# Transformer block with mLSTM, differential attention, memory attention and gated feed-forward

A Trainium2 kernel in Tile, and a series of changes to it. Each change is traced through the code, then its result is given.

The kernel runs one block over 512 prompt rows and 32 sample rows: an mLSTM, differential attention over a paged cache, memory attention, and a gated feed-forward part with a convolution. Prompt activations and weights are split into high and low F32R parts for the TensorEngine, and gemmA and gemmB multiply them in three passes; in gemmA and the down projection the sample rows go through sample_mm, while gemmB takes them with the prompt rows. Weights come from a planned list: pump emits a load into a wp tile of tag W while fewer than nslots (at first four) fetched or waiting tiles are unreturned, and W.free lets the next load be emitted. Generators in Fill and pipe interleave projections with the mLSTM steps. The tile framework generates every semaphore and passes a slot on only when the earlier tile's last accessor is done.

## The inputs

The reference program's inputs, by name, type and shape:

~~~text
x_prompt: float32 [1, 512, 1024]
x_sample: float32 [8, 4, 1024]
cache_dk: float32 [1, 20, 128, 4, 128]
cache_dv: float32 [1, 20, 128, 4, 128]
cache_mem_k: float32 [1, 8, 256, 4, 256]
cache_mem_v: float32 [1, 8, 256, 4, 256]
state_ml_C: float32 [1, 8, 4, 128, 128]
state_ml_n: float32 [1, 8, 4, 128]
state_ml_m: float32 [1, 8, 4]
state_conv: float32 [1, 8, 2, 5504]
page_table: int32 [8, 2]
mem_prompt: float32 [1, 256, 1024]
g_mix_pre: float32 [1, 1024]
g_mix_post: float32 [1, 1024]
w_in: float32 [1, 1024, 3592]
b_if: float32 [1, 8]
g_ml_head: float32 [1, 4, 128]
da_lambda: float32 [1, 4, 64]
g_da_head: float32 [1, 4, 128]
w_out: float32 [1, 1024, 1024]
g_mem_pre: float32 [1, 1024]
g_mem_post: float32 [1, 1024]
g_mem_src: float32 [1, 1024]
w_mq: float32 [1, 1024, 1024]
w_mk: float32 [1, 1024, 1024]
w_mv: float32 [1, 1024, 1024]
w_mo: float32 [1, 1024, 1024]
g_ffn_pre: float32 [1, 1024]
g_ffn_post: float32 [1, 1024]
w_up: float32 [1, 1024, 5504]
w_dw: float32 [1, 3, 5504]
b_dw: float32 [1, 5504]
w_down: float32 [1, 2752, 1024]
~~~

## The kernel

This version passes the check below. Parts that the changes do not touch are left out, as marked.

~~~python
from contextlib import ExitStack
import concourse.bass as bass
import concourse.tile as tile
from concourse import mybir
from concourse._compat import with_exitstack
F32 = mybir.dt.float32
F32R = mybir.dt.float32r
BF16 = mybir.dt.bfloat16
I32 = mybir.dt.int32
AF = mybir.ActivationFunctionType
ALU = mybir.AluOpType
AX = mybir.AxisListType
P = 128
DM = 1024
SEQ = 512
NB = 8
TS = 4
NS = NB * TS
ROWS = SEQ + NS
H = 4
MLW = 512
DFF = 2752
EPS = 1e-6
DMA_SCRATCH = 1024
ML_COLS = 4 * MLW + 8
NKT = 22
LAM_INIT = 0.2
NEG = -1.0e30
CONST_COLS = {}
# ... lines 30 to 34 left out
CONST_W = _off
MASK0, MASK_W = CONST_COLS["cmask"][0], 288
HALF = ((0, 256), (256, ROWS))
class Weights:
    def __init__(self, nslots):
        self.plan, self.tiles, self.used, self.freed, self.nslots = [], [], 0, 0, nslots
    def add(self, emit):
        self.plan.append(emit)
    def get(self):
        i = self.used
        self.used += 1
        self.pump()
        while len(self.tiles) <= i:
            self.tiles.append(self.plan[len(self.tiles)]())
        return self.tiles[i]
    def free(self, n=1):
        self.freed += n
        self.pump()
    def pump(self):
        while len(self.tiles) < len(self.plan) and len(self.tiles) < self.freed + self.nslots:
            if self.plan[len(self.tiles)] is None:
                break
            self.tiles.append(self.plan[len(self.tiles)]())
@with_exitstack
def kernel_body(ctx: ExitStack, tc: tile.TileContext, I, O):
    nc = tc.nc
    MUL, ADD, SUB, MAX, MIN = ALU.mult, ALU.add, ALU.subtract, ALU.max, ALU.min
    NSLOT = 4
    NWARM = 9
    GQ, SQ = nc.sync, nc.scalar
    TB, TORD = 2, [4, 0, 1, 2, 3]
    HORD, HSTEPS = [0, 1, 2, 3, 4], (1, 4, 7, 10, 13)
    MIDK, LR, LP, POS = 4, 0, 1, (0, 2)
    ACTROWS, POOLQ = True, (True, True)
    KSTEPS, VLOADS, NMID, VSTEPS = (3, 7, 11, 15), (13, 15), 3, (0, 1, 3, 5, 6, 7)
    cst = ctx.enter_context(tc.tile_pool(name="cst", bufs=1))
    sp = ctx.enter_context(tc.tile_pool(name="sp", bufs=11))
    wp = ctx.enter_context(tc.tile_pool(name="wp", bufs=NSLOT))
    stg = ctx.enter_context(tc.tile_pool(name="stg", bufs=6))
    npool = ctx.enter_context(tc.tile_pool(name="npool", bufs=5))
    t2p = ctx.enter_context(tc.tile_pool(name="t2p", bufs=8))
    zp = ctx.enter_context(tc.tile_pool(name="zp", bufs=3))
    sm = ctx.enter_context(tc.tile_pool(name="sm", bufs=4))
    psm = ctx.enter_context(tc.tile_pool(name="psm", bufs=5, space=bass.MemoryType.PSUM))
    psa = ctx.enter_context(tc.tile_pool(name="psa", bufs=3, space=bass.MemoryType.PSUM))
    dram = ctx.enter_context(tc.tile_pool(name="dram", bufs=1, space=bass.MemoryType.DRAM))
    def S(shape, dt, name):
        return sp.tile(list(shape), dt, name=name, tag="S")
    def N(name, w=1024):
        return npool.tile([P, 1032], F32, name=name, tag="N")[:, :w]
    def T2(shape, name, dt=F32):
        return t2p.tile(list(shape), dt, name=name, tag="T2")
    def Z(name):
        return zp.tile([P, 512], F32, name=name, tag="Z")
    def at(name="at"):
        return psa.tile([P, 512], F32, name=name, tag="at")
    def mmp(name="mm"):
        return psm.tile([P, 512], F32, name=name, tag="mm")
    def small(w, name, p=P):
        return sm.tile([p, w], F32, name=name, tag=name)
    def view(t, off, dims, p=None):
        a = t.ap[0]
        return bass.AP(t.tensor, t.offset + off, [(a[0], a[1] if p is None else p)] + [tuple(d) for d in dims])
    def v2(t, b):
        return t.rearrange("p (a b) -> p a b", b=b)
    mm = nc.tensor.matmul
    tr = nc.tensor.transpose
    VTT = nc.vector.tensor_tensor
    VTS = nc.vector.tensor_scalar
    STT = nc.vector.scalar_tensor_tensor
    VRED = nc.vector.tensor_reduce
    VCP = nc.vector.tensor_copy
    GTT = nc.gpsimd.tensor_tensor
    ACT = nc.scalar.activation
    dma = nc.sync.dma_start
    def f32(ap):
        return ap.bitcast(F32)
    def split(hi, lo, src, eng=None):
        nc.scalar.copy(out=hi, in_=src)
        (eng or nc.vector).tensor_tensor(out=lo, in0=src, in1=f32(hi), op=SUB)
    def rows(b):
        return (b * P, P) if b < 4 else (SEQ, NS)
    cpk = cst.tile([P, MASK0], F32, name="cpk")
    def con(n, p=P):
        o, w = CONST_COLS[n]
        return cpk[:p, o:o + w]
    ident = con("ident")
    gnames = ["g_mem_src", "g_mix_pre", "g_mem_pre", "g_ffn_pre"]
    gT = cst.tile([P, 40], F32, name="gT")
# ... lines 124 to 132 left out
    def gains(j0, j1, grow):
        c0, n = 8 * j0, 8 * (j1 - j0)
        gps = at("gps")
        tr(gps[:, :n], grow, ident[:n, :n])
        VCP(out=gT[:, c0:c0 + n], in_=gps[:, :n])
    xms = [N("xm") for _ in range(2)]
    def mem_in(b):
        dma(out=xms[b], in_=I["mem_prompt"][0, b * P:(b + 1) * P, :])
# ... lines 141 to 143 left out
    warm = cst.tile([P, 512], BF16, name="warm")
# ... lines 145 to 149 left out
    mhalf = cst.tile([P, 4], F32, name="mhalf")
    nc.gpsimd.memset(mhalf, -0.5)
    mrs = cst.tile([P, 2], F32, name="mrs")
    ACT(out=mrs, in_=mhalf[:, 0:2], func=AF.Square)
    cb = cst.tile([P, 4, P], BF16, name="cb")
    identb, cmaskb, maskTb, maskSb = cb[:, 0, :], cb[:, 1, :], cb[:, 2, :], cb[:NS, 3, :NS]
    def gcol(n, k0, k1):
        j = gnames.index(n)
        return gT[:, 8 * j + k0:8 * j + k1]
    W = Weights(NSLOT)
    def stage():
        return stg.tile([P, 1024], F32, name="wst", tag="st")
    def slot_tile():
        return wp.tile([P, 2, 1024], F32R, name="wslot", tag="W")
    def split_w(sv, st, share):
# ... lines 165 to 169 left out
        for e, c in ((nc.vector, slice(0, m)), (nc.gpsimd, slice(m, 2 * m))):
            e.tensor_tensor(out=sv[:, 1, c], in0=st[:, c], in1=f32(sv[:, 0, c]), op=SUB)
    def slotA(w, k0, n0, nrow=256, share=False):
        def emit():
            st, s = v2(stage(), 512), slot_tile()
# ... lines 175 to 184 left out
        W.add(emit)
    def slotsA(w, n0, share=False):
        for k in range(0, 8, 2):
            slotA(w, k, n0, share=share)
    def slotB(w, ranges, share=False):
        def emit():
            st, s = v2(stage(), P), slot_tile()
# ... lines 192 to 199 left out
    class XT:
        def __init__(self, name, cols=ROWS, sample=True):
            self.t = [[None, None], [None, None]]
            self.name, self.cols = name, cols
            self.s = sm.tile([P, 8, NS], F32, name="xts", tag="xts", bufs=2) if sample else None
# ... lines 205 to 213 left out
        def hi(self, k, c0, c1):
            return self.t[0][k // 4][:, k % 4, c0:c1]
        def lo(self, k, c0, c1):
            return self.t[1][k // 4][:, k % 4, c0:c1]
        def sam(self, k):
            return self.s[:, k, :]
# ... lines 220 to 228 left out
    def rstd(ss, n, w, dim, name="rs"):
        r = small(w, name)
        nc.gpsimd.tensor_scalar(out=r[:n], in0=ss, scalar1=1.0 / dim, scalar2=EPS, op0=MUL, op1=ADD)
        GTT(out=r[:n], in0=r[:n], in1=mhalf[:n, :w], op=ALU.pow)
        return r[:n]
    def sumsq(x, n, junk, name="ssq"):
        ss = small(1, name)
        ACT(out=junk, in_=x, func=AF.Square, accum_out=ss[:n])
        return ss[:n]
    def norm_rows(x, n, act=False):
        h = N("hN")[:n]
        rs = rstd(sumsq(x, n, h), n, 1, DM)
# ... lines 241 to 244 left out
        return h
    def norm_turn(h, n, gname, xt, c0, pool=(True, False)):
        tmps = []
        for q in range(2):
# ... lines 249 to 257 left out
    def norm_T(x, n, gname, xt, c0):
        norm_turn(norm_rows(x, n), n, gname, xt, c0)
    allb = [0, 1, 2, 3, 4]
    class Fill:
        def __init__(self):
            self.q = []
        def add(self, *gens):
            self.q.extend(gens)
        def run(self, amount=1e9):
            while amount > 0 and self.q:
                try:
                    amount -= next(self.q[0])
                except StopIteration:
                    self.q.pop(0)
    F = Fill()
    def run(gen):
        for _ in gen:
            pass
    def pipe(n, *stages):
        for t in range(n + len(stages) - 1):
            for s in reversed(range(len(stages))):
                if 0 <= t - s < n:
                    stages[s](t - s)
            yield
    def sample_mm(ps, xs, w, start, stop):
        for kk, x in enumerate(xs):
            n = x.shape[0]
            for e in range(2):
                g = NS * (2 * kk + e)
                mm(ps[g:g + NS, :256], lhsT=x, rhs=w[:n, kk, 256 * e:256 * e + 256], start=start, stop=stop)
    def sample_sum(ps, dst):
        for e in range(2):
            c = slice(256 * e, 256 * e + 256)
            nc.scalar.copy(out=dst[:, c], in_=ps[NS * e:NS * e + NS, :256])
            VTT(out=dst[:, c], in0=ps[64 + NS * e:64 + NS * e + NS, :256], in1=dst[:, c], op=ADD)
    def gemmA(xt, nk, blocks, evac, block_major=False, before=None, mid=None, late=False):
        ps = {}
        def one(b, k, s):
            if b == 4:
                if k % 2 == 0:
                    sample_mm(ps[b], [xt.sam(k), xt.sam(k + 1)], s[1], k == 0, k == nk - 2)
                return
            s, kk = s[0], k % 2
            c0, n = rows(b)
            mm(ps[b], lhsT=xt.hi(k, c0, c0 + n), rhs=s[:, 0, kk, :], start=(k == 0), stop=False)
            mm(ps[b], lhsT=xt.hi(k, c0, c0 + n), rhs=s[:, 1, kk, :], start=False, stop=False)
            mm(ps[b], lhsT=xt.lo(k, c0, c0 + n), rhs=s[:, 0, kk, :], start=False, stop=(k == nk - 1))
        if block_major:
            slots = [W.get() for _ in range((nk + 1) // 2)]
            for b in blocks:
                if before:
                    before(b)
                ps[b] = mmp()
                for k in range(nk):
                    if k == MIDK and mid:
                        mid()
                    one(b, k, slots[k // 2])
                    if b == blocks[-1] and k % 2 == 1:
                        W.free()
                evac(b, ps[b])
                yield 5.1
        else:
            for b in blocks:
                ps[b] = mmp()
            behind = []
            for k in range(nk):
                if k % 2 == 0:
                    s = W.get()
                    if 4 in blocks:
                        behind.append((k, s))
                        if not late:
                            one(4, *behind.pop(0))
                for b in blocks:
                    if b < 4:
                        one(b, k, s)
                if k % 2 == 1:
                    if len(behind) > 1:
                        one(4, *behind.pop(0))
                    if not late or k > 1:
                        W.free()
                yield sum(0.64 if b < 4 else 0.43 for b in blocks)
            for k, s in behind:
                one(4, k, s)
                W.free()
            for b in blocks:
                evac(b, ps[b])
            yield 0
    def gemmB(xt, evacs, half_first=False):
        if half_first:
            slots = [W.get() for _ in evacs]
            for i, (c0, c1) in enumerate(HALF):
                for s, ev in zip(slots, evacs):
                    ps = mmp()[:, :c1 - c0]
                    for k in range(8):
                        for j, (l, x) in enumerate(((0, xt.hi), (0, xt.lo), (1, xt.hi))):
                            mm(ps, lhsT=s[:, l, k, :], rhs=x(k, c0, c1), start=(k == 0 and j == 0), stop=(k == 7 and j == 2))
                    if i == 1:
                        W.free()
                    ev(i, c0, c1, ps)
                    yield 2.6
            return
        for ev in evacs:
            s = W.get()
            ps = [mmp()[:, :c1 - c0] for c0, c1 in HALF]
            for k in range(8):
                for j, (l, x) in enumerate(((0, xt.hi), (0, xt.lo), (1, xt.hi))):
                    for i, (c0, c1) in enumerate(HALF):
                        mm(ps[i], lhsT=s[:, l, k, :], rhs=x(k, c0, c1), start=(k == 0 and j == 0), stop=(k == 7 and j == 2))
                if k % 2 == 1 and k < 7:
                    yield 1.36
            W.free()
            for i, (c0, c1) in enumerate(HALF):
                ev(i, c0, c1, ps[i])
            yield 1.36
# ... lines 372 to 394 left out
    mem_d = dram.tile([P, 8, 256], F32, name="mem_d")
    mk_d = dram.tile([P, 8, 256], F32, name="mk_d")
    mv_d = dram.tile([256, DM], F32, name="mv_d")
# ... lines 398 to 437 left out
    def x_in(b):
        return I["x_prompt"][0, b * P:(b + 1) * P, :] if b < 4 else I["x_sample"].rearrange("b t d -> (b t) d")
    hT = XT("hT")
    xbs = {}
    def h_in(b):
        xbs[b] = N("xb")[:rows(b)[1]]
        dma(out=xbs[b], in_=x_in(b))
    HB = HORD
# ... lines 446 to 448 left out
    h_in(HB[1])
    for i, _ in enumerate(mem_k()):
        if i in HSTEPS:
            j = HSTEPS.index(i)
            norm_T(xbs[HB[j]], rows(HB[j])[1], "g_mix_pre", hT, rows(HB[j])[0])
            if j + 2 < 5:
                h_in(HB[j + 2])
    for b in range(2):
        for q, t in enumerate(kept[b]):
            nc.scalar.dma_start(out=mem_d[:, 4 * q:4 * q + 4, b * P:b * P + P], in_=t)
    masks = T2([P, MASK_W], "masks")
    SQ.dma_start(out=masks, in_=I["consts"][:, MASK0:])
    nc.gpsimd.tensor_copy(out=identb, in_=ident)
    nc.gpsimd.tensor_copy(out=cb[:, 1:3, :], in_=v2(masks[:, :2 * P], P))
    nc.gpsimd.tensor_copy(out=maskSb, in_=masks[:NS, 2 * P:])
    tb = cst.tile([P, 1028], F32, name="tb", tag="gb")
    oneh = v2(tb[:H, 0:512], P)
    vNs = v2(tb[:NS, 512:1028], 129)
    ta = cst.tile([P, 2, 512], F32, name="ta", tag="xs")
    dvS, kNs = ta[:NS, 0, :], ta[:NS, 1, :]
    vS = cst.tile([P, H, P], F32R, name="vS")
    kS = cst.tile([P, H, P], F32R, name="kS")
    VCP(out=oneh, in_=ident[:H, :H].unsqueeze(2).broadcast_to([H, H, P]))
    lrow = T2([1, 256], "lrow")
    SQ.dma_start(out=lrow, in_=I["da_lambda"].rearrange("o a b -> o (a b)"))
# ... lines 474 to 476 left out
    ls = cst.tile([1, 4], F32, name="ls")
    VRED(out=ls[:, 0:2], in_=lpr, axis=AX.X, op=ADD)
    ACT(out=ls[:, 0:2], in_=ls[:, 0:2], func=AF.Exp)
    VTT(out=ls[:, 2:3], in0=ls[:, 1:2], in1=ls[:, 0:1], op=SUB)
    VTS(out=ls[:, 3:4], in0=ls[:, 2:3], scalar1=LAM_INIT, scalar2=None, op0=SUB)
    nlam = cst.tile([P, 1], F32, name="nlam")
    nc.gpsimd.partition_broadcast(nlam, ls[:, 3:4], channels=P)
    ptab = cst.tile([1, 16], I32, name="ptab")
    SQ.dma_start(out=ptab, in_=I["page_table"].rearrange("(o b) g -> o (b g)", o=1))
    wg = cst.tile([P, 8, 8], F32, name="wg")
    SQ.dma_start(out=wg, in_=w_in[:, 4 * MLW:4 * MLW + 8].rearrange("(k p) n -> p k n", p=P))
    bif = cst.tile([64, 1], F32, name="bif")
    nc.vector.memset(bif, 0.0)
    for j in range(2):
        SQ.dma_start(out=bif[32 * j:32 * j + 4, :], in_=I["b_if"][0, 4 * j:4 * j + 4].unsqueeze(1))
    m0 = cst.tile([H, NB], F32, name="m0")
    SQ.dma_start(out=m0, in_=I["state_ml_m"][0].rearrange("b h -> h b"))
    kT = S([P, H, ROWS], F32, "kT")
    qT = S([P, H, ROWS], F32, "qT")
    vN = S([P, 4, H, 129], F32, "vN")
    def ev_k(h):
        def ev(i, c0, c1, ps):
            nc.scalar.mul(out=kT[:, h, c0:c1], in_=ps, mul=P ** -0.5)
        return ev
    def ev_T(dst, h):
        def ev(i, c0, c1, ps):
            nc.scalar.copy(out=dst[:, h, c0:c1], in_=ps)
        return ev
# ... lines 505 to 512 left out
    for c0, c1 in HALF:
        n = c1 - c0
        ps = mmp()
        for k in range(8):
            mm(ps[:, :n], lhsT=wgr[:, k, :], rhs=hT.hi(k, c0, c1), start=(k == 0), stop=False)
            mm(ps[:, :n], lhsT=wgr[:, k, :], rhs=hT.lo(k, c0, c1), start=False, stop=(k == 7))
        t = T2([64, n], "gt")
        ACT(out=t, in_=ps[64:128, :n], func=AF.Identity, bias=bif)
        VTT(out=ig[:, c0:c1], in0=ps[0:H, :n], in1=t[0:H], op=ADD)
        VTT(out=fg[:, c0:c1], in0=ps[32:32 + H, :n], in1=t[32:32 + H], op=ADD)
    tg = T2([H, ROWS], "tg")
    ACT(out=tg, in_=fg, func=AF.Abs)
    ACT(out=tg, in_=tg, func=AF.Exp, scale=-1.0)
    ACT(out=tg, in_=tg, func=AF.Ln, bias=1.0)
    lf = fg
    STT(out=lf, in0=fg, scalar=0.0, in1=tg, op0=MIN, op1=SUB)
    seg = T2([H, ROWS], "seg")
    nc.gpsimd.memset(seg, 1.0)
    nc.gpsimd.memset(seg[:, 0:SEQ].rearrange("p (c s) -> p c s", s=P)[:, :, 0:1], 0.0)
    nc.gpsimd.memset(v2(seg[:, SEQ:], TS)[:, :, 0:1], 0.0)
    Bc = T2([H, ROWS], "Bc")
    nc.vector.tensor_tensor_scan(out=Bc, data0=seg, data1=lf, initial=0.0, op0=MUL, op1=ADD)
    RR = T2([P, ROWS], "RR")
# ... lines 536 to 540 left out
    VTT(out=s_ig, in0=s_ig, in1=t8, op=MAX)
    nc.vector.memset(v2(lf[:, SEQ:], TS)[:, :, 0:1], NEG)
    Mx = seg
    nc.vector.tensor_tensor_scan(out=Mx, data0=lf, data1=ig, initial=0.0, op0=ADD, op1=MAX)
    E1 = T2([H, ROWS], "E1")
    VTT(out=E1, in0=Bc, in1=Mx, op=SUB)
    ACT(out=RR[64:64 + H], in_=Mx, func=AF.Exp, scale=-1.0)
    dma(out=O["p_ml_m"][0].rearrange("o h -> h o"), in_=Mx[:, SEQ - 1:SEQ])
    dma(out=O["s_ml_m"][0].rearrange("b h -> h b"), in_=v2(Mx[:, SEQ:], TS)[:, :, TS - 1])
    WI = Bc
    VCP(out=WI[:, 0:P], in_=E1[:, 0:P])
    VTT(out=v2(WI[:, P:SEQ], P), in0=v2(E1[:, P:SEQ], P),
        in1=v2(Mx[:, 0:SEQ - P], P)[:, :, P - 1:P].broadcast_to([H, 3, P]), op=ADD)
    VTT(out=v2(WI[:, SEQ:], TS), in0=v2(E1[:, SEQ:], TS), in1=m0.unsqueeze(2).broadcast_to([H, NB, TS]), op=ADD)
    ACT(out=WI, in_=WI, func=AF.Exp)
    VCP(out=RR[32:32 + H], in_=WI)
    VTT(out=v2(tg[:, :SEQ], P), in0=v2(RR[0:H, :SEQ], P), in1=v2(E1[:, :SEQ], P)[:, :, P - 1:P].broadcast_to([H, 4, P]), op=ADD)
    VTT(out=v2(tg[:, SEQ:], TS), in0=v2(RR[0:H, SEQ:], TS), in1=v2(E1[:, SEQ:], TS)[:, :, TS - 1:TS].broadcast_to([H, NB, TS]), op=ADD)
    ACT(out=RR[96:96 + H], in_=tg, func=AF.Exp)
    run(gemmB(hT, [ev_T(qT, h) for h in range(H)]))
    gt4 = cst.tile([P, 5, 4, H], F32, name="gt4")
    ps = at("gtp")
# ... lines 563 to 568 left out
    gq = cst.tile([P, 16], F32, name="gq")
# ... lines 570 to 573 left out
    for h in range(H):
        mm(dps[:, 12 * h:12 * h + 4], lhsT=oneh[:, h, :], rhs=v2(WI[:, :SEQ], P)[:, :, P - 1], start=True, stop=True)
        mm(dps[:, 12 * h + 4:12 * h + 12], lhsT=oneh[:, h, :], rhs=v2(WI[:, SEQ:], TS)[:, :, TS - 1], start=True, stop=True)
    dec = cst.tile([P, H, 12], F32, name="dec")
    VCP(out=dec, in_=dps[:, :48].rearrange("p (h c) -> p h c", c=12))
# ... lines 579 to 595 left out
    def rope(z, n, b):
        zz = v2(z, 64)
        def tab(name):
            o, _ = CONST_COLS[name]
            return cpk[:n, o + 8 * b:o + 8 * b + 8].unsqueeze(1).broadcast_to([n, 8, 8])
# ... lines 601 to 606 left out
        VTT(out=zz[:, :, 0:16], in0=t[:, 0], in1=t[:, 1], op=ADD)
    def to_T(z, n, c0, dst, scale):
        ps = at("tpz")
        pv = v2(ps, P)[:, :, :n]
# ... lines 611 to 614 left out
        else:
            VTS(out=dst[:, :, c0:c0 + n], in0=pv, scalar1=scale, scalar2=None, op0=MUL)
    def ev_dk(b, ps):
        c0, n = rows(b)
# ... lines 619 to 632 left out
    def ev_dv(b, ps):
# ... lines 634 to 637 left out
        else:
            evac_rows(b, ps, dvS)
            dma(out=O["s_dv"][0].rearrange("b t h d -> (b t) (h d)"), in_=dvS)
    soT = S([P, H, ROWS], F32, "soT")
    F.add(gemmA(hT, 8, allb, ev_dk), gemmA(hT, 8, allb, ev_dq), gemmA(hT, 8, allb, ev_dv),
          gemmB(hT, [ev_T(soT, h) for h in range(H)]))
    def ml_scores(b):
        c0, n = rows(b)
        dv = v2(at("mld"), P)[:, :, :n]
        for h in range(H):
            mm(dv[:n, h, :], lhsT=oneh[:, h, :n], rhs=E1[:, c0:c0 + n], start=True, stop=False)
            mm(dv[:n, h, :], lhsT=identb[:n, :n], rhs=maskTb if b < 4 else maskSb, start=False, stop=True)
        dm = T2([n, H, n], "mlD")
        for h in range(H):
            ACT(out=dm[:, h, :], in_=dv[:n, h, :], func=AF.Exp, bias=gt4[:n, b, 0, h:h + 1])
        sv = v2(at("mls"), P)[:, :, :n]
        for h in range(H):
            mm(sv[:n, h, :], lhsT=kT[:, h, c0:c0 + n], rhs=qT[:, h, c0:c0 + n], start=True, stop=True)
        VTT(out=dm, in0=sv[:n], in1=dm, op=MUL)
        return dm
    def ml_norm(b, num, den, dst):
# ... lines 659 to 662 left out
        nc.vector.reciprocal(out=r, in_=r)
        ACT(out=dst, in_=num, func=AF.Square)
        ss = small(H, "mlss")[:n]
        VRED(out=ss, in_=dst, axis=AX.X, op=ADD)
# ... lines 667 to 669 left out
        VTT(out=r, in0=r, in1=rs, op=MUL)
        VTT(out=dst, in0=num, in1=r.unsqueeze(2).broadcast_to([n, H, P]), op=MUL)
    mlh, Cs, dms, wks = {}, {}, {}, {}
    def ml_own(b):
        c0 = b * P
# ... lines 675 to 678 left out
        wks[b] = T2([P, H, P], "wk")
        VTT(out=wks[b], in0=v2(pk, P), in1=gt4[:, b, 3].unsqueeze(2).broadcast_to([P, H, P]), op=MUL)
        F.run(6)
    def ml_state(b):
        if b % 2 == 0:
# ... lines 684 to 701 left out
    def ml_rows(b):
        c0 = b * P
        num = T2([P, H, 129], "num")
        for hp in range(2):
            if b > 0:
                pi = at("mli")
                for j in range(2):
                    h = 2 * hp + j
                    mm(pi[:, 129 * j:129 * j + 129], lhsT=qT[:, h, c0:c0 + P], rhs=Cs[b - 1][:, h, :], start=True, stop=True)
                for j in range(2):
                    h = 2 * hp + j
                    nc.scalar.mul(out=num[:, h], in_=pi[:, 129 * j:129 * j + 129], mul=gt4[:, b, 1, h:h + 1])
            pn = at("mln")
            for j in range(2):
                h = 2 * hp + j
                mm(pn[:, 129 * j:129 * j + 129], lhsT=dms[b][:, h, :], rhs=vN[:, b, h, :], start=True, stop=True)
            nv = num[:, 2 * hp:2 * hp + 2]
            if b > 0:
                VTT(out=nv, in0=v2(pn[:, :258], 129), in1=nv, op=ADD)
            else:
                VCP(out=nv, in_=v2(pn[:, :258], 129))
        ml_norm(b, num[:, :, 0:P], num[:, :, P], mlh[b])
        F.run(3)
    run(pipe(4, ml_own, ml_state, ml_rows))
    C = Cs[3]
    dma(out=O["p_ml_C"][0, 0].rearrange("h d e -> d h e"), in_=C[:, :, 0:P])
    nst = cst.tile([P, H], F32, name="nst")
    VCP(out=nst, in_=C[:, :, P])
    ps = at("npt")
    tr(ps[:H, :P], nst, ident)
    nrow = T2([H, P], "nrow")
    VCP(out=nrow, in_=ps[:H, :P])
    dma(out=O["p_ml_n"][0, 0], in_=nrow)
    sm_t = ml_scores(4)
    pk = at("mlks")
    for h in range(H):
        tr(pk[:NS, h * P:(h + 1) * P], kT[:, h, SEQ:], ident)
    VTT(out=v2(kNs, P), in0=v2(pk[:NS], P), in1=gt4[:NS, 4, 3].unsqueeze(2).broadcast_to([NS, H, P]), op=MUL)
    nc.scalar.copy(out=kS[0:NS], in_=v2(kNs, P))
    nc.scalar.copy(out=kS[NS:2 * NS], in_=v2(kNs, P))
    for g in (2, 3):
        VTT(out=kS[g * NS:g * NS + NS], in0=v2(kNs, P), in1=f32(kS[0:NS]), op=SUB)
    F.run(4)
    qzm = N("qzm")
    nc.gpsimd.memset(qzm, 0.0)
# ... lines 747 to 752 left out
    nT = cst.tile([P, H, NB], F32, name="nT")
    VCP(out=nT, in_=ps[:, :NS].rearrange("p (b h) -> p h b", h=H))
    pd = at("mldn")
    for h in range(H):
        mm(pd[:, 8 * h:8 * h + 8], lhsT=kNs[:, h * P:(h + 1) * P], rhs=con("dmask", NS), start=True, stop=True)
    pg = at("mlg")
    for h in range(H):
        hr = slice(NS * h, NS * h + NS)
        mm(pg[hr, 4:12], lhsT=qT[:, h, SEQ:], rhs=nT[:, h, :], start=True, stop=True)
        mm(pg[hr, 12:13], lhsT=sm_t[:, h, :], rhs=vNs[:, h, P:P + 1], start=True, stop=True)
    VTT(out=gq[:, 4:12], in0=pg[:, 4:12], in1=con("selX"), op=MUL)
    VCP(out=gq[:, 12:13], in_=pg[:, 12:13])
    den = gq[:, 13:14]
    VRED(out=den, in_=gq[:, 4:12], axis=AX.X, op=ADD)
    STT(out=den, in0=den, scalar=gq[:, 1:2], in1=gq[:, 12:13], op0=MUL, op1=ADD)
    nTn = cst.tile([P, NB, H], F32, name="nTn")
    nv = nTn.rearrange("p b h -> p h b")
    VTT(out=nv, in0=nT, in1=dec[:, :, 4:12], op=MUL)
    VTT(out=nv, in0=nv, in1=v2(pd[:, 0:32], NB), op=ADD)
    ps = at("nTt")
    tr(ps[:NS, :P], nTn.rearrange("p b h -> p (b h)"), ident)
    nrow1 = T2([NS, P], "nrow1")
    VCP(out=nrow1, in_=ps[:NS, :P])
    dma(out=O["s_ml_n"][0].rearrange("b h d -> (b h) d"), in_=nrow1)
    pi = at("mlsi")
    csts, vzs = {}, {}
    def mls_values(i):
        g, h = i // H, i % H
        vzs[i] = T2([P, 4, P], "vz", F32R)
        GTT(out=vzs[i], in0=f32(vS[:, h, :]).unsqueeze(1).broadcast_to([P, 4, P]),
            in1=con("selX")[:, 4 * g:4 * g + 4].unsqueeze(2).broadcast_to([P, 4, P]), op=MUL)
    def mls_load(g, h):
        csts[g, h] = T2([P, 4, P], "Cs")
        dma(out=csts[g, h], in_=I["state_ml_C"][0, 4 * g:4 * g + 4, h].rearrange("b d e -> d b e"))
    def mls_update(i):
        g, h = i // H, i % H
        cs_t = csts[g, h]
        if h == 0:
            for b in range(4):
                for k in range(H):
                    mm(pi[NS * k:NS * k + NS, 0:P], lhsT=qzm[:, 256 * k + (4 * g + b) * NS:256 * k + (4 * g + b + 1) * NS],
                       rhs=csts[g, k][:, b, :], start=(g + b == 0), stop=(g == 1 and b == 3))
        pu = at("mlus")
        mm(pu, lhsT=kS[:, h, :], rhs=vzs[i], start=True, stop=True)
        for b in range(4):
            STT(out=cs_t[:, b, :], in0=cs_t[:, b, :], scalar=dec[:, h, 4 + 4 * g + b:5 + 4 * g + b], in1=pu[:, b * P:(b + 1) * P],
                op0=MUL, op1=ADD)
        dma(out=O["s_ml_C"][0, 4 * g:4 * g + 4, h].rearrange("b d e -> d b e"), in_=cs_t)
        if g == 0:
            mls_load(1, h)
        F.run(2.5)
    for h in range(H):
        mls_load(0, h)
    run(pipe(2 * H, mls_values, mls_update))
    pn = at("mlsn")
    for h in range(H):
        mm(pn[NS * h:NS * h + NS, 0:P], lhsT=sm_t[:, h, :], rhs=vNs[:, h, 0:P], start=True, stop=True)
    num = T2([P, 2, P], "numS")
    nc.scalar.copy(out=num[:, 0], in_=pn[:, 0:P])
    STT(out=num[:, 0], in0=pi[:, 0:P], scalar=gq[:, 1:2], in1=num[:, 0], op0=MUL, op1=ADD)
# ... lines 813 to 815 left out
    nc.vector.reciprocal(out=r, in_=r)
    ACT(out=num[:, 1], in_=num[:, 0], func=AF.Square, accum_out=ss)
    VTT(out=ss, in0=ss, in1=r, op=MUL)
    VTT(out=ss, in0=ss, in1=r, op=MUL)
    rs = rstd(ss, P, 1, P, "mlrs")
    VTT(out=r, in0=r, in1=rs, op=MUL)
    hs_t = cst.tile([P, P], F32, name="mlhs")
    VTS(out=hs_t, in0=num[:, 0], scalar1=r, scalar2=None, op0=MUL)
    mixT = XT("mixT")
    def out_gate():
        for h in range(H):
            ACT(out=soT[:, h], in_=soT[:, h], func=AF.Sigmoid)
            nc.gpsimd.tensor_scalar(out=soT[:, h], in0=soT[:, h], scalar1=gT[:, 32 + h:33 + h], scalar2=1.0, op0=MUL, op1=MUL)
        yield 0
# ... lines 830 to 843 left out
    csz = cst.tile([P, NB, NS], F32, name="csz")
    nc.gpsimd.memset(csz, 0.0)
    def sample_exp(sall, b, ps, nm, su):
        VRED(out=nm[:, b:b + 1], in_=ps, axis=AX.X, op=MAX, negate=True)
        ACT(out=sall[:, b, :], in_=ps, func=AF.Exp, bias=nm[:, b:b + 1], accum_out=su[:, b:b + 1])
    def sample_softmax(sall, su, coef, sel, oname):
        cf = small(NB, "scf")
        nc.vector.reciprocal(out=cf, in_=su)
        if coef is not None:
            VTS(out=cf, in0=cf, scalar1=coef, scalar2=None, op0=MUL)
        VTT(out=cf, in0=cf, in1=sel, op=MUL)
        VTT(out=view(csz, 0, [(64, NB // 2), (48, 2), (1, 16)]),
            in0=con("comb").unsqueeze(1).unsqueeze(1).broadcast_to([P, NB // 2, 2, 16]),
            in1=cf.rearrange("p (i e) -> p i e", e=2).unsqueeze(3).broadcast_to([P, NB // 2, 2, 16]), op=MUL)
        az = S([P, 2, H, NB * NS], F32, oname + "z")
        nc.gpsimd.memset(az, 0.0)
        w = sall.shape[2]
        pa = at("spa")
        for e in range(2):
            for i in range(NB // 2):
                mm(pa[NS * i:NS * i + NS, :w], lhsT=csz[:, 2 * i + e, :], rhs=sall[:, 2 * i + e, :], start=(e == 0), stop=(e == 1))
        a = Z("spc")[:, :w]
        nc.scalar.copy(out=a, in_=pa[:, :w])
        pT = at("spt")
        for g in range(2):
            tr(pT[:, g * P:(g + 1) * P], a[:, g * P:(g + 1) * P], ident)
        for g in range(2):
            src = pT[:, g * 128:(g + 1) * 128].rearrange("p (b h t) -> p h b t", b=NB, h=H)
            for h in range(H):
                nc.scalar.copy(out=view(az, g * 1024 + h * 256, [(36, NB), (1, TS)]), in_=src[:, h])
        return a, [az[:, 0], az[:, 1]]
    def gather(name, b, g, out):
        v = nc.sync.value_load(ptab[0:1, 2 * b + g:2 * b + g + 1], min_val=0, max_val=I[name].shape[1] - 1)
        dma(out=out, in_=I[name][0, bass.ds(v, 1)].rearrange("n s h d -> (n s) (h d)"))
# ... lines 878 to 890 left out
    xd = [dram.tile([ROWS, DM], F32, name=f"x_d{i}") for i in range(2)]
    def gbc(name):
        g = cst.tile([P, 1028], F32, name="gb", tag="gb")
        dma(out=g[:, :DM], in_=I[name][0].partition_broadcast(P))
        return g[:, :DM]
    def proj_add(xt, gname, src, gname2, dst, order=None, scale=None):
        g = gbc(gname)
        y0, s0, xb, pend, ready, target = {}, {}, {}, [], [], []
        def ssq(b, y, nm):
            n = rows(b)[1]
            ss = sm.tile([P, 1], F32, name=nm, tag=nm, bufs=6)
# ... lines 902 to 912 left out
        def before(b):
            n = rows(b)[1]
            xb[b] = N("xb")[:n]
            dma(out=xb[b], in_=src(b))
# ... lines 917 to 934 left out
        def rows_of(x, n, c0):
# ... lines 936 to 939 left out
            rs = sm.tile([P, 1], F32, name="rsd", tag="rsd", bufs=5)
            VCP(out=rs[:n], in_=rstd(sumsq(x, n, N("hN")[:n]), n, 1, DM))
            scale[1].append((rs[:n], c0, n))
        def mid():
            if len(pend) > LP:
                norm_turn(*pend.pop(0))
# ... lines 946 to 954 left out
    qz = sm.tile([P, H, 2, 2, 16], F32, name="qz", tag="qz", bufs=1)
# ... lines 956 to 960 left out
    def dk_load(b):
        st = stage()
        kst[b] = [st[:, 0:512], st[:, 512:1024]]
        for g in range(2):
            gather("cache_dk", b, g, kst[b][g])
    def dk_turn(b):
        kt = kts[b] = wp.tile([P, H, 260], F32, name="kT", tag="W")
# ... lines 968 to 980 left out
    def da_soft(i):
# ... lines 982 to 995 left out
        rc = sm.tile([P, 2], F32, name="rc", tag="rc", bufs=6)
# ... lines 997 to 1017 left out
    def da_end(i):
        if i % H == H - 1:
            da_post(outs[i // H], P, i // H * P)
    cv = cst.tile([P, 1], F32, name="cv")
# ... lines 1022 to 1039 left out
    anew = sm.tile([NS, H, NB, TS], F32, name="anew", tag="anew", bufs=1)
# ... lines 1041 to 1043 left out
    def dv_load(b):
        st = vts[b] = stage()
        for g in range(2):
            gather("cache_dv", b, g, st[:, 512 * g:512 * g + 512])
    def dv_out(b):
        for g in range(2):
            for h in range(H):
                mm(ops[NS * h:NS * h + NS, :P], lhsT=az[g][:, h, b * NS:(b + 1) * NS],
                   rhs=vts[b][:, g * 512 + h * P:g * 512 + (h + 1) * P], start=(b == 0 and g == 0), stop=False)
# ... lines 1053 to 1101 left out
    qs = sm.tile([P, 8, NS], F32, name="qs", tag="qz", bufs=1)
    qh, ql = [], []
    def ev_q(m):
        if m % 2 == 0:
            qh.append(npool.tile([P, 2, 516], F32R, name="qh", tag="N"))
        if m % 4 == 0:
            ql.append(S([P, 4, SEQ], F32R, "ql"))
        def ev(i, c0, c1, ps):
            n = min(c1, SEQ) - c0
            q = qh[m // 2][:, m % 2, c0:c0 + n]
            nc.scalar.mul(out=q, in_=ps[:, :n], mul=1.0 / 16.0)
            STT(out=ql[m // 4][:, m % 4, c0:c0 + n], in0=ps[:, :n], scalar=1.0 / 16.0, in1=f32(q), op0=MUL, op1=SUB)
            if i == 1:
                nc.scalar.mul(out=qs[:, m, :], in_=ps[:, n:n + NS], mul=1.0 / 16.0)
        return ev
# ... lines 1117 to 1159 left out
    kst, kts, vts = {}, {}, {}
    def mk_load(i):
        b, c = i // 2, i % 2
        kst[i] = stage()
        dma(out=kst[i], in_=I["cache_mem_k"][0, b, c * P:(c + 1) * P].rearrange("t h d -> t (h d)"))
    def mk_turn(i):
        b, c = i // 2, i % 2
        if c == 0:
            kts[b] = wp.tile([P, 8, 256], F32, name="kT", tag="W")
        for q in range(2):
            ps = at("tpk")
            for j in range(4):
                tr(ps[:, j * P:(j + 1) * P], kst[i][:, (4 * q + j) * P:(4 * q + j + 1) * P], ident)
            (VCP if q else nc.scalar.copy)(out=kts[b][:, 4 * q:4 * q + 4, c * P:(c + 1) * P], in_=v2(ps, P))
    def mk_scores(i):
        b, c = i // 2, i % 2
        if c == 0:
            return
        ps = mmp("ssc")[:, :256]
        for c in range(2):
            for h in range(H):
                mm(ps[NS * h:NS * h + NS], lhsT=qs[:, 2 * h + c], rhs=kts[b][:, 2 * h + c, :], start=(c == 0), stop=(c == 1))
        sample_exp(sall, b, ps, nm, su)
    def mv_load(b):
        vts[b] = wp.tile([P, 2, DM], F32, name="vt", tag="W")
        dma(out=vts[b], in_=I["cache_mem_v"][0, b].rearrange("(c p) h d -> p c (h d)", p=P))
    def mv_out(b):
        for c in range(2):
            for h in range(H):
                mm(pso[NS * h:NS * h + NS], lhsT=az[c][:, h, b * NS:(b + 1) * NS], rhs=vts[b][:, c, 256 * h:256 * h + 256],
                   start=(b == 0 and c == 0), stop=(b == NB - 1 and c == 1))
    sall = S([P, NB, 256], F32, "cas")
    nm, su = small(NB, "snm"), small(NB, "ssu")
    prompt = pipe(8, ch_soft, lambda i: None, ch_turn, ch_out)
    for i, _ in enumerate(gemmB(hqT, [ev_q(m) for m in range(4, 8)])):
        pass
    for t, _ in enumerate(pipe(2 * NB, mk_load, mk_turn, mk_scores)):
        if t in KSTEPS:
            next(prompt, None)
        if t in VLOADS:
            mv_load(VLOADS.index(t))
    _, az = sample_softmax(sall, su, None, con("selX"), "ca")
    for _ in range(NMID):
        next(prompt, None)
    pso = mmp("pso")[:, :256]
    for n0 in (0, 512):
        slotsA(w_mo, n0)
    W.nslots = NSLOT
    for b in range(NB):
        if b >= len(VLOADS):
            mv_load(b)
    W.pump()
    for b in range(NB):
        mv_out(b)
        if b in VSTEPS:
            next(prompt, None)
    run(prompt)
    oS = Z("oS")[:, :256]
    nc.scalar.copy(out=oS, in_=pso)
# ... lines 1219 to 1224 left out
    NUT = 43
    cvT = S([P, NUT, 20], F32, "cvT")
    conv0 = I["state_conv"][0].rearrange("b j c -> (b j) c")
    def conv_in(t, p0, o, c0, n):
        dma(out=t[p0:p0 + 16, o:o + n], in_=conv0[:, c0:c0 + n])
        dma(out=t[p0 + 16:p0 + 19, o:o + n], in_=I["w_dw"][0][:, c0:c0 + n])
        dma(out=t[p0 + 19:p0 + 20, o:o + n], in_=I["b_dw"][:, c0:c0 + n])
# ... lines 1232 to 1265 left out
    rsb = cst.tile([P, ROWS], F32, name="rsb")
# ... lines 1267 to 1278 left out
    ys = cst.tile([P, 2, 256], F32, name="ys", tag="xs")
    EXT = 2 + SEQ + NB * 6
    class Up:
        def __init__(self, ti, cvo):
            self.ti, self.cvo = ti, cvo
# ... lines 1284 to 1303 left out
    def gate(j, ua, ug, act, i):
# ... lines 1305 to 1314 left out
        def sv(c):
            return c[:n, SEQ:].rearrange("p (b j) -> p b j", j=6)[:, :, 2:6]
        VTT(out=v2(a[:, SEQ:], TS), in0=sv(ca), in1=sv(cg), op=MUL)
        split(act[i // 2][:n, i % 2, 0, :], act[i // 2][:n, i % 2, 1, :], a)
        t = sm.tile([P, NS], F32, name="acs", tag="acs", bufs=5)
# ... lines 1320 to 1323 left out
    def ups_of(gi):
# ... lines 1325 to 1327 left out
        cvo = sm.tile([P, 144], F32, name="cvo", tag="cvo", bufs=2)
# ... lines 1329 to 1338 left out
        for i, j in enumerate(js):
            if i >= first:
                run(gemmB(fT, [t.ev for t in tiles[i]]))
            acs[i] = gate(j, tiles[i][0], tiles[i][-1], act, i)
            yield
        pc, sc = O["p_conv"][0, 0], O["s_conv"][0].rearrange("b j c -> (b j) c")
# ... lines 1345 to 1362 left out
    for gi, js in enumerate(groups):
        run(ups)
        last = gi == len(groups) - 1
        if not last:
            ups = ups_of(gi + 1)
            next(ups)
        act, acs = acts[gi], acss[gi]
        nk = len(js)
        def one(b, ps, i, s):
            n = P if js[i] < 21 else 64
            t = act[i // 2][:n, i % 2]
            st, en = i == 0, i == nk - 1
            if b == 4:
                if i % 2 == 0:
                    sample_mm(ps, [acs[i], acs[i + 1]], s[1], st, i == nk - 2)
                return
            s = s[0]
            c0 = b * P
            mm(ps, lhsT=t[:, 0, c0:c0 + P], rhs=s[:n, 0, i % 2, :], start=st, stop=False)
            mm(ps, lhsT=t[:, 0, c0:c0 + P], rhs=s[:n, 1, i % 2, :], start=False, stop=False)
            mm(ps, lhsT=t[:, 1, c0:c0 + P], rhs=s[:n, 0, i % 2, :], start=False, stop=en)
        def add_y(b, ps, n0):
            c = slice(n0, n0 + 512)
            if b < 4:
                y = yp[b // 2][:, b % 2, c]
            else:
                y, ps = ys[:, n0 // 512], ps[:, :256]
            if gi == 0:
                nc.scalar.copy(out=y, in_=ps)
            else:
                VTT(out=y, in0=ps, in1=y, op=ADD)
            if b == 4 and last:
                for e in range(2):
                    c = slice(n0 + 256 * e, n0 + 256 * e + 256)
                    nc.scalar.copy(out=yf[:, c], in_=y[NS * e:NS * e + NS])
                    t = T2([NS, 256], "yft")
                    VCP(out=t, in_=y[64 + NS * e:64 + NS * e + NS])
                    VTT(out=yf[:, c], in0=yf[:, c], in1=t, op=ADD)
            if last:
                n = rows(b)[1]
                y = y if b < 4 else yf[:, n0:n0 + 512]
                ss = yss[b, n0] = sm.tile([P, 1], F32, name="yss", tag="yss", bufs=7)[:n]
                ACT(out=Z("sqj")[:n], in_=y, func=AF.Square, accum_out=ss)
                z = zs[b, n0] = T2([P, 512], "zy")[:n]
                (VTT if n0 else GTT)(out=z, in0=y, in1=gf[:n, n0:n0 + 512], op=MUL)
        yss, zs = {}, {}
        if last:
            yf = N("yf")[:NS]
        if not last:
            for n0 in (0, 512):
                ps = {b: mmp() for b in allb}
                for i in range(nk):
                    if i % 2 == 0:
                        s = W.get()
                    for b in sorted(allb, reverse=i % 2 == 0):
                        one(b, ps[b], i, s)
                    if i % 2 == 1 or i == nk - 1:
                        W.free()
                for b in allb:
                    add_y(b, ps[b], n0)
            continue
        wd = []
        def chunk(b, n0):
            while len(wd) < (nk // 2 if n0 == 0 else nk):
                wd.append(W.get())
            ps = mmp()
            for i in range(nk):
                one(b, ps, i, wd[(n0 and nk // 2) + i // 2])
            add_y(b, ps, n0)
        def end(b):
            c0, n = rows(b)
            xb = xf[b]
            VTT(out=yss[b, 512], in0=yss[b, 0], in1=yss[b, 512], op=ADD)
            rs = rstd(yss[b, 512], n, 1, DM)
            out = O["y_prompt"][0, c0:c0 + n, :] if b < 4 else O["y_sample"].rearrange("b t d -> (b t) d")
            for i in range(2):
                c = slice(512 * i, 512 * i + 512)
                z = zs[b, 512 * i]
                if i == 0 and b < TB:
                    nc.scalar.mul(out=z, in_=z, mul=rs)
                    GTT(out=xb[:, c], in0=xb[:, c], in1=z, op=ADD)
                else:
                    STT(out=xb[:, c], in0=z, scalar=rs, in1=xb[:, c], op0=MUL, op1=ADD)
                dma(out=out[:, c], in_=xb[:, c])
        xf = {}
        def x_back(b):
            c0, n = rows(b)
            xf[b] = N("xf")[:n]
            dma(out=xf[b], in_=xd[1][c0:c0 + n, :])
# ... lines 1452 to 1454 left out
        chunk(TORD[1], 0)
        for i, b in enumerate(TORD):
            if i > 1:
                chunk(b, 0)
# ... lines 1459 to 1462 left out
_INS = ['x_prompt', 'x_sample', 'cache_dk', 'cache_dv', 'cache_mem_k', 'cache_mem_v', 'state_ml_C', 'state_ml_n',
# ... lines 1464 to 1466 left out
_OUTS = [('y_prompt', (1, 512, 1024)), ('y_sample', (8, 4, 1024)), ('p_dk', (1, 1, 512, 4, 128)),
# ... lines 1468 to 1474 left out
    def put(name, a):
        o, w = CONST_COLS[name]
        c[:a.shape[0], o:o + w] = a
# ... lines 1478 to 1502 left out
def kernel(**inputs):
# ... lines 1504 to 1512 left out
    for name, a in given.items():
        arrays[f"in_{name}_dram"] = a
        ins[name] = nc.dram_tensor(f"in_{name}_dram", a.shape, _mybir.dt.from_np(a.dtype), kind="ExternalInput").ap()
    for i, (name, shape) in enumerate(_OUTS):
        outs[name] = nc.dram_tensor(f"out_{i}_dram", shape, F32, kind="ExternalOutput").ap()
# ... lines 1518 to 1522 left out
~~~

## The check

Each version is built for the chip and then run in the instruction-level simulator with its race detector on. The run must end, and the outputs must be finite and agree with the reference within bounds. A version can fail by a data race (a PSUM bank conflict among them), a semaphore race, a deadlock, NaN or inf, wrong values, a read of memory that it has not written, or a refusal by the build. The simulator fills memory that was never written with NaN and refuses most reads of bytes that still belong to an earlier tile. Tile gives a tile its slot at its first write; tiles of one tag take their slots in the order in which the code first writes them, while other ready work may be reordered; a deadlock over slots is found when the kernel is built.

## Change 1, to the kernel above

This one passes the check and is taken as given; a later change starts from it.

~~~diff
--- before.py
+++ after.py
@@ -463,6 +463,10 @@
     nc.gpsimd.tensor_copy(out=maskSb, in_=masks[:NS, 2 * P:])
     tb = cst.tile([P, 1028], F32, name="tb", tag="gb")
     oneh = v2(tb[:H, 0:512], P)
+    hsel = cst.tile([P, H], F32, name="hsel")
+    VTT(out=hsel, in0=ident[:, 0:H], in1=ident[:, 32:32 + H], op=ADD)
+    ones_r = cst.tile([P, P], F32R, name="ones_r")
+    nc.scalar.activation(out=ones_r, in_=ident, func=AF.Identity, scale=0.0, bias=1.0)
     vNs = v2(tb[:NS, 512:1028], 129)
     ta = cst.tile([P, 2, 512], F32, name="ta", tag="xs")
     dvS, kNs = ta[:NS, 0, :], ta[:NS, 1, :]
@@ -544,6 +548,9 @@
     nc.vector.tensor_tensor_scan(out=Mx, data0=lf, data1=ig, initial=0.0, op0=ADD, op1=MAX)
     E1 = T2([H, ROWS], "E1")
     VTT(out=E1, in0=Bc, in1=Mx, op=SUB)
+    E2 = T2([P, ROWS], "E2", F32R)
+    nc.gpsimd.memset(f32(E2), 0.0)
+    split(E2[0:H], E2[32:32 + H], E1)
     ACT(out=RR[64:64 + H], in_=Mx, func=AF.Exp, scale=-1.0)
     dma(out=O["p_ml_m"][0].rearrange("o h -> h o"), in_=Mx[:, SEQ - 1:SEQ])
     dma(out=O["s_ml_m"][0].rearrange("b h -> h b"), in_=v2(Mx[:, SEQ:], TS)[:, :, TS - 1])
~~~

## Change 2, to the kernel above

~~~diff
--- before.py
+++ after.py
@@ -768,7 +768,7 @@
     nTn = cst.tile([P, NB, H], F32, name="nTn")
     nv = nTn.rearrange("p b h -> p h b")
     VTT(out=nv, in0=nT, in1=dec[:, :, 4:12], op=MUL)
-    VTT(out=nv, in0=nv, in1=v2(pd[:, 0:32], NB), op=ADD)
+    VTT(out=nv, in0=nv, in1=v2(pd[:, 32:64], NB), op=ADD)
     ps = at("nTt")
     tr(ps[:NS, :P], nTn.rearrange("p b h -> p (b h)"), ident)
     nrow1 = T2([NS, P], "nrow1")
~~~

The change makes the addition that completes nTn take columns 32 to 63 of pd in place of columns 0 to 31. Two things are to be checked: whether the mldn matmuls write every column of pd that this addition reads, and whether nTn, and through it s_ml_n, receives each head's own product of kNs and dmask.

The loop `mm(pd[:, 8 * h:8 * h + 8]` runs for h from 0 to 3 and writes columns 0 to 7, 8 to 15, 16 to 23 and 24 to 31. No other printed line writes pd. The addition reads `v2(pd[:, 32:64], NB)`, columns 32 to 63, so none of its 32 columns has a writer in this tile.

pd is `at("mldn")`, one of many tiles of tag at that pass through three psa slots; the `at("mln")` tiles of ml_rows filled columns 0 to 257 there. The Trainium skill, in "PSUM — Partial Sum Buffer", states that a starting matmul clears has_written bits over the bank, not data. Columns 32 to 63 are therefore not pd's bytes, and the simulator refuses this read.

Head h's product of kNs and dmask lies at column 8h, so the shifted slice holds no head's product. nTn, nrow1 and s_ml_n would be wrong on a chip too, but the refusal at the addition comes before any output is compared.

Verdict: it reads memory that it has not written, or goes out of bounds.

Result: the version read memory that it had not written, or went out of bounds.

~~~text
RuntimeError: Attempt to read data for psum tensor mldn_2310 (id: 122) accessed memory that's potentially conflicting with
  - mln_2162 (line 90, id: 112)
~~~

## Change 3, on top of change 1

This one passes the check and is taken as given; later changes start from it.

~~~diff
--- before.py
+++ after.py
@@ -325,19 +325,22 @@
                     s = W.get()
                     if 4 in blocks:
                         behind.append((k, s))
-                        if not late:
-                            one(4, *behind.pop(0))
+                        if k % 4 == 2 and not late:
+                            while behind:
+                                one(4, *behind.pop(0))
                 for b in blocks:
                     if b < 4:
                         one(b, k, s)
                 if k % 2 == 1:
-                    if len(behind) > 1:
-                        one(4, *behind.pop(0))
+                    if k == 5:
+                        while len(behind) > 1:
+                            one(4, *behind.pop(0))
                     if not late or k > 1:
                         W.free()
                 yield sum(0.64 if b < 4 else 0.43 for b in blocks)
             for k, s in behind:
                 one(4, k, s)
+            if behind:
                 W.free()
             for b in blocks:
                 evac(b, ps[b])
@@ -650,10 +653,13 @@
           gemmB(hT, [ev_T(soT, h) for h in range(H)]))
     def ml_scores(b):
         c0, n = rows(b)
-        dv = v2(at("mld"), P)[:, :, :n]
-        for h in range(H):
-            mm(dv[:n, h, :], lhsT=oneh[:, h, :n], rhs=E1[:, c0:c0 + n], start=True, stop=False)
-            mm(dv[:n, h, :], lhsT=identb[:n, :n], rhs=maskTb if b < 4 else maskSb, start=False, stop=True)
+        eb = T2([P, H, n], "mlE", F32R)
+        GTT(out=eb, in0=f32(E2[:, c0:c0 + n]).unsqueeze(1).broadcast_to([P, H, n]),
+            in1=hsel.unsqueeze(2).broadcast_to([P, H, n]), op=MUL)
+        dv = at("mld")[:, :H * n].rearrange("p (h n) -> p h n", n=n)
+        mm(dv[:n], lhsT=ones_r[:, :n], rhs=eb, start=True, stop=False)
+        mm(dv[:n], lhsT=identb[:n, :n], rhs=(maskTb if b < 4 else maskSb).unsqueeze(1).broadcast_to([n, H, n]),
+           start=False, stop=True)
         dm = T2([n, H, n], "mlD")
         for h in range(H):
             ACT(out=dm[:, h, :], in_=dv[:n, h, :], func=AF.Exp, bias=gt4[:n, b, 0, h:h + 1])
@@ -739,6 +745,18 @@
     nrow = T2([H, P], "nrow")
     VCP(out=nrow, in_=ps[:H, :P])
     dma(out=O["p_ml_n"][0, 0], in_=nrow)
+    csts, vzs = {}, {}
+    for g in range(2):
+        for h in range(0, H, 2):
+            t = stage().rearrange("p (j b e) -> p j b e", j=2, b=4)
+            for j in range(2):
+                csts[g, h + j] = t[:, j]
+                dma(out=t[:, j], in_=I["state_ml_C"][0, 4 * g:4 * g + 4, h + j].rearrange("b d e -> d b e"))
+    def mls_values(i):
+        g, h = i // H, i % H
+        vzs[i] = T2([P, 4, P], "vz", F32R)
+        GTT(out=vzs[i], in0=f32(vS[:, h, :]).unsqueeze(1).broadcast_to([P, 4, P]),
+            in1=con("selX")[:, 4 * g:4 * g + 4].unsqueeze(2).broadcast_to([P, 4, P]), op=MUL)
     sm_t = ml_scores(4)
     pk = at("mlks")
     for h in range(H):
@@ -782,15 +800,6 @@
     VCP(out=nrow1, in_=ps[:NS, :P])
     dma(out=O["s_ml_n"][0].rearrange("b h d -> (b h) d"), in_=nrow1)
     pi = at("mlsi")
-    csts, vzs = {}, {}
-    def mls_values(i):
-        g, h = i // H, i % H
-        vzs[i] = T2([P, 4, P], "vz", F32R)
-        GTT(out=vzs[i], in0=f32(vS[:, h, :]).unsqueeze(1).broadcast_to([P, 4, P]),
-            in1=con("selX")[:, 4 * g:4 * g + 4].unsqueeze(2).broadcast_to([P, 4, P]), op=MUL)
-    def mls_load(g, h):
-        csts[g, h] = T2([P, 4, P], "Cs")
-        dma(out=csts[g, h], in_=I["state_ml_C"][0, 4 * g:4 * g + 4, h].rearrange("b d e -> d b e"))
     def mls_update(i):
         g, h = i // H, i % H
         cs_t = csts[g, h]
@@ -805,12 +814,8 @@
             STT(out=cs_t[:, b, :], in0=cs_t[:, b, :], scalar=dec[:, h, 4 + 4 * g + b:5 + 4 * g + b], in1=pu[:, b * P:(b + 1) * P],
                 op0=MUL, op1=ADD)
         dma(out=O["s_ml_C"][0, 4 * g:4 * g + 4, h].rearrange("b d e -> d b e"), in_=cs_t)
-        if g == 0:
-            mls_load(1, h)
         F.run(2.5)
-    for h in range(H):
-        mls_load(0, h)
-    run(pipe(2 * H, mls_values, mls_update))
+    run(pipe(2 * H, mls_values, lambda i: None, lambda i: None, mls_update))
     pn = at("mlsn")
     for h in range(H):
         mm(pn[NS * h:NS * h + NS, 0:P], lhsT=sm_t[:, h, :], rhs=vNs[:, h, 0:P], start=True, stop=True)
@@ -1198,13 +1203,24 @@
     sall = S([P, NB, 256], F32, "cas")
     nm, su = small(NB, "snm"), small(NB, "ssu")
     prompt = pipe(8, ch_soft, lambda i: None, ch_turn, ch_out)
+    for i in range(6):
+        mk_load(i)
     for i, _ in enumerate(gemmB(hqT, [ev_q(m) for m in range(4, 8)])):
-        pass
-    for t, _ in enumerate(pipe(2 * NB, mk_load, mk_turn, mk_scores)):
-        if t in KSTEPS:
+        if i % 4 == 3:
+            for j in (i // 2 - 1, i // 2):
+                mk_turn(j)
+                mk_load(j + 6)
+    for b in range(NB):
+        mk_scores(2 * b + 1)
+        if b < 4:
+            for j in (2 * b + 8, 2 * b + 9):
+                mk_turn(j)
+                if j + 6 < 2 * NB:
+                    mk_load(j + 6)
+        else:
+            mv_load(b - 4)
+        if b % 2 == 1:
             next(prompt, None)
-        if t in VLOADS:
-            mv_load(VLOADS.index(t))
     _, az = sample_softmax(sall, su, None, con("selX"), "ca")
     for _ in range(NMID):
         next(prompt, None)
@@ -1375,13 +1391,17 @@
             next(ups)
         act, acs = acts[gi], acss[gi]
         nk = len(js)
+        behind = []
         def one(b, ps, i, s):
             n = P if js[i] < 21 else 64
             t = act[i // 2][:n, i % 2]
             st, en = i == 0, i == nk - 1
             if b == 4:
-                if i % 2 == 0:
-                    sample_mm(ps, [acs[i], acs[i + 1]], s[1], st, i == nk - 2)
+                behind.append((i, s))
+                if i % 4 == 2 or i == nk - 2:
+                    for j, t in behind:
+                        sample_mm(ps, [acs[j], acs[j + 1]], t[1], j == 0, j == nk - 2)
+                    behind.clear()
                 return
             s = s[0]
             c0 = b * P
@@ -1422,7 +1442,8 @@
                     if i % 2 == 0:
                         s = W.get()
                     for b in sorted(allb, reverse=i % 2 == 0):
-                        one(b, ps[b], i, s)
+                        if b < 4 or i % 2 == 0:
+                            one(b, ps[b], i, s)
                     if i % 2 == 1 or i == nk - 1:
                         W.free()
                 for b in allb:
@@ -1433,7 +1454,7 @@
             while len(wd) < (nk // 2 if n0 == 0 else nk):
                 wd.append(W.get())
             ps = mmp()
-            for i in range(nk):
+            for i in range(0, nk, 2 if b == 4 else 1):
                 one(b, ps, i, wd[(n0 and nk // 2) + i // 2])
             add_y(b, ps, n0)
         def end(b):
~~~

## Change 4, on top of change 3

~~~diff
--- before.py
+++ after.py
@@ -332,15 +332,13 @@
                     if b < 4:
                         one(b, k, s)
                 if k % 2 == 1:
-                    if k == 5:
-                        while len(behind) > 1:
-                            one(4, *behind.pop(0))
+                    if len(behind) > 1:
+                        one(4, *behind.pop(0))
                     if not late or k > 1:
                         W.free()
                 yield sum(0.64 if b < 4 else 0.43 for b in blocks)
             for k, s in behind:
                 one(4, k, s)
-            if behind:
                 W.free()
             for b in blocks:
                 evac(b, ps[b])
@@ -1229,7 +1227,7 @@
         slotsA(w_mo, n0)
     W.nslots = NSLOT
     for b in range(NB):
-        if b >= len(VLOADS):
+        if b >= 4:
             mv_load(b)
     W.pump()
     for b in range(NB):
~~~

The change makes gemmA run one waiting sample step after any odd k when more than one waits, calls W.free for each leftover step, and starts the later mv_load loop at 4. Two things are to be checked: whether W.free calls match W.get calls in every gemmA, late or not, and whether each vts[b] is loaded into a wp slot before mv_out(b) reads it.

With nk of 8 and block 4 present, gemmA calls W.get at k = 0, 2, 4 and 6. Without late, samples 0 and 2 run at k = 2 and samples 4 and 6 at k = 6, so behind is never longer than one at an odd k and is empty at the end; W.free falls at k = 1, 3, 5 and 7. With late, sample 0 runs at k = 3, 2 at k = 5 and 4 at k = 7, each followed by one W.free, and the leftover sample 6 brings the fourth. Four gets meet four frees either way. The block_major branch fetches four and frees four at the odd k of `blocks[-1]`.

In the score loop, mv_load(b - 4) at b = 4 to 7 fills vts[0] to vts[3], each after mk_scores has read one of kts[4] to kts[7]. The later loop fills vts[4] to vts[7]. Those four first writes wait for mv_out(0) to mv_out(3), which read only vts[0] to vts[3] and az. Each mv_out(b) then waits for the DMA into vts[b], so all eight are loaded before they are read.

Verdict: it passes the check.

Result: the version passed the check.

## Change 5, on top of change 3

~~~diff
--- before.py
+++ after.py
@@ -1229,7 +1229,7 @@
         slotsA(w_mo, n0)
     W.nslots = NSLOT
     for b in range(NB):
-        if b >= len(VLOADS):
+        if b >= 4:
             mv_load(b)
     W.pump()
     for b in range(NB):
~~~

The change starts the mv_load loop that follows the slotsA calls at b equal to 4 instead of len(VLOADS). Two things are to be checked: whether the mv_load(b - 4) calls and this loop together fill every vts[b] that mv_out reads, and whether the wp slots for vts[4] onward can be released by mv_out without waiting on a later first write of tag W.

NB is 8. The score loop calls `mv_load(b - 4)` for b = 4, 5, 6 and 7, which sets vts[0] to vts[3]. The loop after the slotsA calls now runs mv_load for b = 4 to 7, which sets vts[4] to vts[7]. Together they name each index from 0 to 7 once, and every mv_load moves both halves c of the cache rows into its tile, so mv_out finds each vts[b] complete.

The first writes of tag W run vts[0] to vts[3], then vts[4] to vts[7]. The slotsA calls only append to the plan; `W.pump()`, which emits the first of those loads, stands after the loop. kts[4] to kts[7] have each been read by mk_scores before the mv_load of the same pass. So vts[4] needs the slot of vts[0], which is released by mv_out(0), and so on to vts[7] and mv_out(3). Those four calls read vts[0] to vts[3] and az from the earlier sample_softmax and write pso. None needs vts[4] or a weight of the pump, so no wait closes a circle.

Verdict: it passes the check.

Result: the version passed the check.

## Change 6, on top of change 3

~~~diff
--- before.py
+++ after.py
@@ -325,9 +325,8 @@
                     s = W.get()
                     if 4 in blocks:
                         behind.append((k, s))
-                        if k % 4 == 2 and not late:
-                            while behind:
-                                one(4, *behind.pop(0))
+                        if not late:
+                            one(4, *behind.pop(0))
                 for b in blocks:
                     if b < 4:
                         one(b, k, s)
@@ -1229,7 +1228,7 @@
         slotsA(w_mo, n0)
     W.nslots = NSLOT
     for b in range(NB):
-        if b >= len(VLOADS):
+        if b >= 4:
             mv_load(b)
     W.pump()
     for b in range(NB):
~~~

The change makes gemmA without late run each sample step as soon as its slot is fetched, and starts the later mv_load loop at 4. Two things are to be checked: whether the frees at odd k and the one under "if behind:" together return every slot exactly once in both late modes, and whether every vts[b] read by mv_out is loaded by one of the mv_load calls.

Without late, gemmA appends (k, s) at each even k and pops it at once through `one(4, *behind.pop(0))`. behind is therefore empty at every odd k and after the loop. With nk of 8, W.free runs at k = 1, 3, 5 and 7 and the branch `if behind:` is not taken: four frees for four gets.

With late and block 4 present, behind holds samples 0, 2 and 4 at k = 5; the `while` runs 0 and 2 and keeps 4. After the loop samples 4 and 6 run, and since that `for` removes nothing, `if behind:` gives one free. The frees at k = 3, 5 and 7 bring the total to four. The free at k = 3 precedes sample 0, but it hands over no bytes: the load it emits gets a slot only after the old tile's last reader.

mv_load(b - 4) for b = 4 to 7 sets vts[0] to vts[3], and the later loop sets vts[4] to vts[7]. All eight indices that mv_out reads are loaded, the last four into slots that mv_out(0) to mv_out(3) release.

Verdict: it passes the check.

Result: the version passed the check.
